# A change to a kernel

A Trainium2 kernel in raw Bass. Each change is traced through the code before it is run; then its result is given, and at the end why.

## The inputs

From the reference program:

~~~python
D_MODEL = 1024
BATCH = 1
SEQ = 512
DEPTH = 1
CHUNK = 64
EPS = 1e-6
NEG_INF = -1e30
SSD_EXPAND = 2
D_SSD = SSD_EXPAND * D_MODEL
SSD_HEAD_DIM = 64
SSD_HEADS = D_SSD // SSD_HEAD_DIM
SSD_GROUPS = 4
SSD_STATE = 128
CONV_K = 4
CONV_DIM = D_SSD + 2 * SSD_GROUPS * SSD_STATE
ATTN_HEAD_DIM = 64
ATTN_HEADS = D_MODEL // ATTN_HEAD_DIM
ATTN_KV_HEADS = 4
ROPE_DIM = ATTN_HEAD_DIM // 4
ROPE_THETA = 500000.0
IDX_HEADS = 8
IDX_DIM = 64
DSA_MAX_TOPK = 256
QBLOCK = 128
IN_SIZES = (D_SSD, CONV_DIM, SSD_HEADS,
            ATTN_HEADS * ATTN_HEAD_DIM, ATTN_KV_HEADS * ATTN_HEAD_DIM, ATTN_KV_HEADS * ATTN_HEAD_DIM,
            IDX_HEADS * IDX_DIM, IDX_DIM, IDX_HEADS,
            D_MODEL, D_MODEL)
IN_DIM = sum(IN_SIZES)
PEER_HEADS = 8
PEER_TOPK = 16
N_KEYS = 128
N_EXPERTS = N_KEYS * N_KEYS
PEER_DKEY = 128
PEER_BLOCK = 128
kernel_name = "hybrid_ssd_dsa_peer_adaln_block"
~~~

The reference program's inputs, by name, type and shape:

~~~text
x: float32 [1, 512, 1024]
c: float32 [1, 1024]
positions: int32 [1, 512]
w_ada: float32 [1, 1024, 6144]
b_ada: float32 [1, 6144]
g_norm1: float32 [1, 1024]
g_norm2: float32 [1, 1024]
w_in: float32 [1, 1024, 9320]
conv_w: float32 [1, 4, 3072]
conv_b: float32 [1, 3072]
dt_bias: float32 [1, 32]
a_log: float32 [1, 32]
d_skip: float32 [1, 32]
g_ssd: float32 [1, 2048]
q_norm_g: float32 [1, 64]
k_norm_g: float32 [1, 64]
w_ssd_br: float32 [1, 2048, 1024]
w_attn_br: float32 [1, 1024, 1024]
w_out: float32 [1, 1024, 1024]
w_peer_q: float32 [1, 1024, 1024]
peer_subkeys: float32 [1, 8, 2, 128, 64]
peer_u: float32 [1, 16384, 1024]
peer_v: float32 [1, 16384, 1024]
~~~

## The kernel

This version passes the check below. Parts that the changes do not touch are left out, as marked.

~~~python
from contextlib import ExitStack
import numpy as np
import concourse.bass as bass
from concourse import mybir
P = 128
T, D = 512, 1024
NT, NK = T // P, D // P
CHUNK = 64
EPS = 1e-6
NEG = -1e30
SSD_H, SSD_P, SSD_G, SSD_N = 32, 64, 4, 128
D_SSD = SSD_H * SSD_P
NY = D_SSD // P
NX = (D_SSD + 2 * SSD_G * SSD_N) // P
CONV_K = 4
AH, KVH, DH = 16, 4, 64
IH = 8
TOPK = 128
ROT = 8
ROPE_THETA = 500000.0
PH, PK, NKEYS = 8, 16, 128
C_Z, C_XBC, C_DT = 0, 2048, 5120
C_Q, C_K, C_QI, C_KI, C_G = 5152, 6176, 6688, 7200, 7272
NSMALL = SSD_H + 64 + IH
CW = 512
GT = 8
NG = NKEYS // GT
TC = 32
NTC = T // TC
NUP = NKEYS
ROUTE = 12
# ... lines 32 to 35 left out
TWO_PI = 2 * np.pi
# ... lines 37 to 39 left out
MAGIC = 12582912.0
PI_F = 3.1415925
class Steps:
    def __init__(self, eng, sem):
        self.eng, self.sem, self.n, self.off = eng, sem, 0, 0
    def __call__(self, ins):
        ins.then_inc(self.sem, 1)
        self.n += 1
        return ins
    def wait(self):
        self.eng.wait_ge(self.sem, self.n + self.off)
    def enter(self, i, per):
        self.start, self.per, self.off = self.n, per, i * per
    def leave(self, count):
        assert self.n - self.start == self.per, (self.n - self.start, self.per)
        self.n, self.off = self.start + self.per * count, 0
class Section:
    def __init__(self, before, blocks, units):
        self.blocks, self.units = blocks, units
        self.u0 = before.u1 if before else 0
        self.b0 = before.b1 if before else 0
        self.p0 = before.p1 if before else 0
        self.u1 = self.u0 + blocks * units
        self.b1 = self.b0 + blocks
        self.p1 = self.p0 + blocks * (units - 1)
# ... lines 65 to 77 left out
def build(nc, A, stop=99):
    F, R, U32, I32 = mybir.dt.float32, mybir.dt.float32r, mybir.dt.uint32, mybir.dt.int32
    ALU, ACT, AX = mybir.AluOpType, mybir.ActivationFunctionType, mybir.AxisListType
    SMALL, QI, KV, Q, Z, GATES, XBC, BR_S, BR_A, OUT, PQ = sections()
    PU0 = PQ.u1
    NMID = Z.blocks + GATES.blocks
    S0 = Z.u0
    BASE = 16512
    KB = 1024
    def at(name, shape, dt, kb):
        return nc.alloc_sbuf_tensor_at(name, shape, dt, offset=BASE + int(kb * KB))
    xT = at("xT", [P, NK, T], F, 0)
    hTh = at("hTh", [P, NK, T], R, 16)
    hTl = at("hTl", [P, NK, T], R, 32)
# ... lines 92 to 95 left out
    def const(name, shape, dt=F):
        n = 4 * int(np.prod(shape[1:]))
        t = nc.alloc_sbuf_tensor_at(name, shape, dt, offset=BASE + cpos[0])
        cpos[0] += (n + 31) // 32 * 32
        assert cpos[0] <= 88 * KB, name
        return t
# ... lines 102 to 106 left out
    mod = const("mod", [P, 48])
# ... lines 108 to 112 left out
    a2 = const("a2", [P, NK])
# ... lines 114 to 126 left out
    acs = const("acs", [P, NT, SSD_H])
# ... lines 128 to 165 left out
    cum = at("cum", [P, T], F, R0 + 72)
    selm = at("selm", [P, T], F, R0 + 74)
    asm = at("asm", [P, 3, AH], F, R0 + 89)
    tk8 = at("tk8", [P, 16], F, R0 + 90)
    attnT = at("attnT", [P, NK, T], F, R0 + 48)
    st = at("st", [P, D_SSD], F, 16)
    seg = at("seg", [P, SSD_H, P], F, 24)
    zc = at("zc", [P, D_SSD], F, 40)
    cbm = at("cbm", [P, SSD_G, P], F, R0 + 64)
    btok = at("btok", [P, SSD_G, P], F, R0 + 66)
    ytmp = at("ytmp", [P, T], F, R0 + 68)
    xd = at("xd", [P, D_SSD], F, R0 + 72)
    xsk = at("xsk", [P, D_SSD], F, R0 + 80)
# ... lines 179 to 181 left out
    ssm = at("ssm", [P, 6, SSD_H], F, R0 + 106)
# ... lines 183 to 193 left out
    hf2 = at("hf2", [P, NK, T], F, R0 + 16)
    rms2 = at("rms2", [P, 2, T], F, R0 + 64)
# ... lines 196 to 220 left out
    z_d = nc.dram_tensor("z_scratch", (NT, P, D_SSD), F, kind="Internal").ap()
    g_d = nc.dram_tensor("gates_scratch", (16, P, T), F, kind="Internal").ap()
    acs_d = nc.dram_tensor("acs_scratch", (SSD_H, T), F, kind="Internal").ap()
    a_d = nc.dram_tensor("activations_scratch", (NUP, P, T), F, kind="Internal").ap()
    w_d = nc.dram_tensor("expert_gates_scratch", (NTC, P, NKEYS * TC), F, kind="Internal").ap()
    ctx = ExitStack()
    with ctx:
        bank = [ctx.enter_context(nc.psum_tensor(f"bank{i}", [P, 512], F)) for i in range(8)]
        def sem(name):
            return ctx.enter_context(nc.semaphore(name))
# ... lines 231 to 242 left out
        h_made, h_hi, h_ready = sem("h_made"), sem("h_hi"), sem("h_ready")
# ... lines 244 to 249 left out
        rl_used, s_done, neg_max = sem("rl_used"), sem("s_done"), sem("neg_max")
        exp_done, pt_done, pt_evac = sem("exp_done"), sem("pt_done"), sem("pt_evac")
        pv_done, o_ready, ot_done = sem("pv_done"), sem("o_ready"), sem("ot_done")
        attn_ready, dt_in, sp_exp = sem("attn_ready"), sem("dt_in"), sem("sp_exp")
        sp_ln, sp_relu, ad_done = sem("sp_ln"), sem("sp_relu"), sem("ad_done")
        acs_done, acs_cp, acsT_tp = sem("acs_done"), sem("acs_cp"), sem("acsT_tp")
        acsT_ready, acsd_out, seg_in = sem("acsT_ready"), sem("acsd_out"), sem("seg_in")
        z_in, xp_done, b_done = sem("z_in"), sem("xp_done"), sem("b_done")
        b_copied, cb_done, alast_done = sem("b_copied"), sem("cb_done"), sem("alast_done")
        decay_done, segmin_done, segexp_done = sem("decay_done"), sem("segmin_done"), sem("segexp_done")
        m_ready, yo_done, y_used = sem("m_ready"), sem("yo_done"), sem("y_used")
        qk_hi, qk_split, x_again = sem("qk_hi"), sem("qk_split"), sem("x_again")
        xd_done, xdd_done, st_decayed = sem("xd_done"), sem("xdd_done"), sem("st_decayed")
# ... lines 263 to 281 left out
        def last_unit_waits(eng, s, b, j):
            if j == 1:
                if not (isinstance(b, int) and s.b0 + b == 0):
                    eng.wait_ge(acc_done, 4 * s.b0 + b * 4)
            else:
                n = s.p0 + b * (s.units - 1) + max(j - 1, 0)
                if not (isinstance(n, int) and n == 0):
                    eng.wait_ge(unit_used, n)
        def src_n(src):
            return int(np.prod(src.shape[1:]))
        def first_units(sp):
            sp.dma_start(raw[:, 0, 0:2 * NSMALL].rearrange("p (a c) -> p a c", a=2),
                         A["w_small"][0:256, :].rearrange("(a p) c -> p a c", a=2)).then_inc(raw_full[0], 16)
        def expert_free(eng, n, r=0):
            if isinstance(r, int) and n + r < 2:
                if n + r == 0:
                    eng.wait_ge(unit_used, PQ.p1)
                else:
                    eng.wait_ge(acc_done, 4 * PQ.b1)
            else:
                eng.wait_ge(up_done, r + (n - 1))
        def down_free(eng, n, r=0):
            if isinstance(r, int) and n + r < 2:
                eng.wait_ge(up_done, NUP - 1 + n + r)
            else:
                eng.wait_ge(down_done, r + (n - 1))
        def picks_evac(i):
            nc.scalar.wait_ge(selT_tp, i + 1)
            nc.scalar.activation(selT[:, :, i * P:(i + 1) * P],
                                 bank[4][:, 0:3 * P].rearrange("p (a t) -> p a t", a=3), ACT.Copy).then_inc(selT_done, 1)
        BR_S_free0 = BR_S.b0 - NMID
        h_pair = (hTh, hTl)
        sb = (4, 5, 0)
        yb = (6, 0)
        def out_t(pe, i):
            pe.wait_ge(o_ready, 2 * i + 2)
            for b in range(2):
                if i:
                    pe.wait_ge(attn_ready, 2 * i)
                for f in range(4):
                    ins = pe.transpose(bank[1 + b][:, f * P:(f + 1) * P], otok[:, (4 * b + f) * P:(4 * b + f + 1) * P], ident[:])
                ins.then_inc(ot_done, 1)
        def picks_t(pe, i):
            pe.wait_ge(sel_ready, i + 1)
            if i:
                pe.wait_ge(selT_done, i)
            for e in range(3):
                ins = pe.transpose(bank[4][:, e * P:(e + 1) * P], sel[:, e], ident[:])
            ins.then_inc(selT_tp, 1)
        @block.sync
        def _(sp):
# ... lines 333 to 347 left out
            def load(src, s, b, j):
                if s.u0 < S0 or s is Z and isinstance(b, int):
                    if s is not SMALL:
                        sp.wait_ge(lo_done, s.u0 + j - 3 + b * s.units)
                else:
                    sp.wait_ge(pool_split, s.u0 - S0 + j - 3 + b * s.units)
                sp.dma_start(raw[:, j % 4, 0:src_n(src)]
                             .rearrange("p (a c) -> p a c", a=2), src).then_inc(raw_full[j % 4], 16)
            def unit_src(w, c0, n, j):
                return w[256 * j:256 * j + 256, c0:c0 + n].rearrange("(a p) c -> p a c", a=2)
# ... lines 358 to 395 left out
            for m in range(NK):
                sp.wait_ge(out_made, m + 1)
                sp.dma_start(A["out"][m * P:(m + 1) * P, :], xT[:, m, :]).then_inc(out_done, 16)
            sp.wait_ge(out_done, 16 * NK)
        @block.gpsimd
        def _(pool):
# ... lines 402 to 416 left out
            def load_ada(n):
                k, c = n // 2, n % 2
                pool.dma_start(adap[:, c], wa[k, :, 2048 * (c + 1):2048 * (c + 2)]).then_inc(adap_in[c], 16)
# ... lines 420 to 442 left out
            def pool_lo(n, r=0):
                pool.wait_ge(hi_done, r + (S0 + n + 1))
                pool.tensor_tensor(wlo[:, n % 2], raw[:, n % 4], whi[:, n % 2].bitcast(F),
                                   ALU.subtract).then_inc(pool_split, 1)
            pool_lo(0)
            for n in range(NMID):
# ... lines 449 to 452 left out
                if n == 1:
                    pool.wait_ge(acsT_ready, 1)
                    pool.dma_start(acs_d, acsT[:]).then_inc(acsd_out, 16)
            for k in range(2):
                pool.wait_ge(stg_out[k], 16 * NMID // 2)
            pool.wait_ge(acsd_out, 16)
            with pool.Fori(0, XBC.blocks) as b:
                for j in range(1, 5):
                    pool_lo(XBC.u0 - S0 + j, b * 4)
            if stop <= 2:
                return
            pool.wait_ge(acc_done, 4 * XBC.b1)
            for i in range(NT):
                if i:
                    pool.wait_ge(y_used, SSD_G * i)
                pool.dma_start(seg[:], acs_d[:, i * P:(i + 1) * P].partition_broadcast(P)).then_inc(seg_in, 16)
                pool.dma_start(zc[:], z_d[i]).then_inc(z_in, 16)
                if i == NT - 1:
                    continue
                pool.wait_ge(decay_done, i + 1)
                pool.wait_ge(xd_done, i + 1)
                pool.tensor_tensor(xdd[:].rearrange("p (h d) -> p h d", d=SSD_P),
                                   xd[:].rearrange("p (h d) -> p h d", d=SSD_P),
                                   ssm[:, 1].unsqueeze(2).to_broadcast([P, SSD_H, SSD_P]), ALU.mult).then_inc(xdd_done, 1)
                pool.wait_ge(yo_done, SSD_G * i + SSD_G)
                pool.tensor_tensor(st[:].rearrange("p (h d) -> p h d", d=SSD_P),
                                   st[:].rearrange("p (h d) -> p h d", d=SSD_P),
                                   ssm[:, 2].unsqueeze(2).to_broadcast([P, SSD_H, SSD_P]), ALU.mult).then_inc(st_decayed, 1)
                if i == 0:
                    pool.dma_start(xT[:], A["xT"].rearrange("(k p) t -> p k t", p=P)).then_inc(x_again, 16)
            if stop <= 3:
                return
            def load_gate(n):
                if n >= 2:
                    pool.wait_ge(gate_used, n - 1)
                pool.dma_start(gring[:, n % 2], g_d[n]).then_inc(gate_in[n % 2], 16)
# ... lines 489 to 501 left out
            if stop <= 4:
                return
            pool.wait_ge(h_ready, 2 * NK)
            step(pool.memset(skbd[:], 0.0))
            step.wait()
# ... lines 507 to 510 left out
            def up_lo(n, r=0):
                pool_lo(PU0 - S0 + n, r)
            wv = w_d.rearrange("c p (g n) -> p c g n", n=GT * TC)
            av = a_d.rearrange("(g e) p t -> g p e t", e=GT)
            def load_activations(g):
                pool.dma_start(ain[:], av[bass.ds(g, 1)].rearrange("o p e t -> p (o e) t")).then_inc(ain_in, 16)
            def load_gates(g):
                pool.dma_start(gg[:].rearrange("p c e t -> p c (e t)"),
                               wv[:, :, bass.ds(g, 1), :].rearrange("p c o n -> p c (o n)")).then_inc(gg_in, 16)
# ... lines 520 to 545 left out
        def _(act):
            step = Steps(act, act_step)
            def hi(s, b, j):
                u = s.u0 + j + b * s.units
                act.wait_ge(raw_full[j % 4], 16 * (s.u0 // 4 + j // 4 + 1) + b * (4 * s.units))
                last_unit_waits(act, s, b, j)
                n = 2 * NSMALL if s is SMALL else 1024
                act.activation(whi[:, j % 2, 0:n], raw[:, j % 4, 0:n], ACT.Copy).then_inc(hi_done, 1)
            def hi_next(s, b, nxt, is_last):
                if is_last:
                    if nxt is not None:
                        hi(nxt, 0, 0)
                else:
                    hi(s, b + 1, 0)
# ... lines 560 to 572 left out
            def evac(s, b, t, dst, src, func=ACT.Copy, wait=True, free=True):
                if wait:
                    act.wait_ge(acc_done, 4 * s.b0 + t + 1 + b * 4)
                ins = act.activation(dst, src, func)
                if free:
                    ins.then_inc(acc_free, 1)
                return ins
# ... lines 580 to 602 left out
            def staged(s, b, func, n, is_last, nxt):
                for j in range(1, 4):
                    hi(s, b, j)
                hi_next(s, b, nxt, is_last)
                if n >= 2:
                    act.wait_ge(stg_out[n % 2], 16 * (n // 2))
                for t in range(4):
                    act.wait_ge(acc_done, 4 * s.b0 + t + 1 + b * 4)
                    act.activation(stg[:, n % 2, t], bank[t][:], func).then_inc(stg_full, 1)
            def mid_block(n):
                if n < Z.blocks:
                    staged(Z, n, ACT.Silu, n, n == Z.blocks - 1, GATES)
                else:
                    staged(GATES, n - Z.blocks, ACT.Sigmoid, n, n == NMID - 1, XBC)
# ... lines 617 to 647 left out
            for n in range(2, NMID):
                mid_block(n)
                if n == 2:
                    for m in range(6):
                        act.activation(qTh[:, m], qT[:, m], ACT.Copy).then_inc(qk_hi, 1)
                if n == 3:
                    for m in range(6, 8):
                        act.activation(qTh[:, m], qT[:, m], ACT.Copy).then_inc(qk_hi, 1)
                    for m in range(4):
                        act.activation(kTh[:, m], kT[:, m], ACT.Copy).then_inc(qk_hi, 1)
            def attn_out(i):
                for b in range(2):
                    act.wait_ge(ot_done, 2 * i + b + 1)
                    act.activation(attnT[:, 4 * b:4 * b + 4, i * P:(i + 1) * P],
                                   bank[1 + b][:].rearrange("p (f t) -> p f t", f=4), ACT.Copy).then_inc(attn_ready, 1)
            for i in range(NT):
                nk = P * (i + 1)
# ... lines 665 to 676 left out
            def xbc_block(b, first, is_last):
                for j in range(1 if first else 2, 4):
                    hi(XBC, b, j)
                hi_next(XBC, b, BR_S, is_last)
                for t in range(4):
                    act.wait_ge(acc_done, 4 * XBC.b0 + t + 1 + b * 4)
                    if not first:
                        act.wait_ge(conv_done, b * 4 + (t - 3))
                    act.activation(craw[:, t], bank[t][:], ACT.Copy).then_inc(acc_free, 1)
                if not is_last:
                    hi(XBC, b + 1, 1)
            def silus(b):
                for t in range(4):
                    act.wait_ge(conv_done, b * 4 + (t + 1))
                    act.activation(xbc[:, bass.ds(b * 4 + t, 1), :], cacc[:, t:t + 1], ACT.Silu).then_inc(silu_done, 1)
# ... lines 692 to 702 left out
            for i in range(NT):
                act.wait_ge(b_done, i + 1)
                act.activation(btok[:].rearrange("p g n -> p (g n)"), bank[4][:], ACT.Copy).then_inc(b_copied, 1)
                act.wait_ge(alast_done, i + 1)
                step(act.activation(ssm[:, 1], ssm[:, 1], ACT.Exp))
                act.activation(ssm[:, 2], ssm[:, 0], ACT.Exp).then_inc(decay_done, 1)
                for g in range(SSD_G):
                    act.wait_ge(segmin_done, SSD_G * i + g + 1)
                    act.activation(seg[:, 8 * g:8 * g + 8], seg[:, 8 * g:8 * g + 8], ACT.Exp).then_inc(segexp_done, 1)
                for g in range(SSD_G):
                    act.wait_ge(y_used, SSD_G * i + g + 1)
                    step.wait()
                    step(act.activation(ysq[:], yt[:, 512 * g:512 * g + 512], ACT.Square, accum_out=ssm[:, 3, g:g + 1]))
                step.wait()
                act.sem_inc(ysq_done, 1)
                act.wait_ge(yn_done, 2 * i + 1)
                act.activation(ssm[:, 4, 0:4], ssm[:, 4, 0:4], ACT.Sqrt).then_inc(yrt_done, 1)
                for b in range(2):
                    act.wait_ge(yt_done, 4 * i + b + 1)
# ... lines 722 to 731 left out
            for k in range(NY):
                if k == 0:
                    act.wait_ge(y_done, 8 * NT)
                act.activation(yh[:, k], xbc[:, k], ACT.Copy).then_inc(y_hi, 1)
            act.wait_ge(y_split, NY)
            for k in range(NK):
                act.activation(ah[:, k], attnT[:, k], ACT.Copy).then_inc(a_split_hi, 1)
            def section_hi(s, nxt, between=None):
                for b in range(s.blocks):
                    for j in range(1, s.units):
                        hi(s, b, j)
                    hi_next(s, b, nxt, b == s.blocks - 1)
                    if between:
                        between(b)
            section_hi(BR_S, BR_A)
            def merged_hi(b):
                for t in range(4):
                    m = 4 * b + t
                    act.wait_ge(mg_done, m + 1)
                    act.activation(mh[:, m], mg[:, m], ACT.Copy).then_inc(m_hi, 1)
            section_hi(BR_A, OUT, merged_hi)
            section_hi(OUT, PQ)
            for k in range(NK):
                act.wait_ge(x1_done, k + 1)
                act.activation(sq2[:, k], xT[:, k], ACT.Square).then_inc(sq_done, 1)
            act.wait_ge(ms_done, 2)
            act.activation(rms2[:, 1], rms2[:, 0], ACT.Sqrt).then_inc(rt_done, 1)
            for k in range(NK):
                act.wait_ge(h_made, NK + k + 1)
                act.activation(hTh[:, k], hf2[:, k], ACT.Copy).then_inc(h_hi, 1)
            for b in range(PQ.blocks):
                for j in range(1, 4):
                    hi(PQ, b, j)
                if b == 0:
                    hi(PQ, 1, 0)
                elif stop > 4:
                    act.wait_ge(raw_full[0], 16 * (PU0 // 4 + 1))
                    act.wait_ge(unit_used, PQ.p1)
                    act.activation(whi[:, 0], raw[:, 0], ACT.Copy).then_inc(hi_done, 1)
                for t in range(4):
                    act.wait_ge(acc_done, 4 * (PQ.b0 + b) + t + 1)
                    act.activation(pqT[:, 4 * b + t], bank[t][:], ACT.Copy).then_inc(acc_free, 1)
            if stop <= 4:
                return
            for n in range(4 * NT):
                act.wait_ge(sc_done, n + 1)
                act.activation(sc[:, n // 4, 2 * (n % 4):2 * (n % 4) + 2].rearrange("p h a n -> p (h a n)"),
                               bank[2 + n % 2][:], ACT.Copy).then_inc(sc_full, 1)
            av = a_d.rearrange("(c j) p t -> j c p t", j=4)
            def up_hi(n, r=0):
                act.wait_ge(raw_full[n % 4], 16 * (PU0 // 4 + n // 4 + 1) + r * 4)
                expert_free(act, n, r)
                act.activation(whi[:, n % 2], raw[:, n % 4], ACT.Copy).then_inc(hi_done, 1)
            def down_hi(n, r=0):
                act.wait_ge(raw_full[n % 4], 16 * ((PU0 + NUP) // 4 + n // 4 + 1) + r * 4)
                down_free(act, n, r)
                act.activation(whi[:, n % 2], raw[:, n % 4], ACT.Copy).then_inc(hi_done, 1)
            def up_unit(n, c=0, is_last=False, first=False):
                r = c * 4
                act.wait_ge(up_done, r + (n + 1))
                if is_last:
                    down_hi(n + 2 - NUP)
                else:
                    up_hi(n + 2, r)
                if not first:
                    act.wait_ge(spilled[n % 2], 16 * (n // 2) + r * 8)
                act.activation(gel[:, n % 2], bank[n % 2][:], ACT.Gelu).then_inc(gelu_done, 1)
                act.wait_ge(gelu_done, r + (n + 1))
                act.dma_start(av[n % 4][bass.ds(c + n // 4, 1)].rearrange("o p t -> p (o t)"), gel[:, n % 2]).then_inc(spilled[n % 2], 16)
            def act_part(g, t, par):
                act.wait_ge(gated, g * GT + (t + 1))
                act.activation(ach[:, par, t], ain[:, t], ACT.Copy).then_inc(act_hi, 1)
            up_hi(1)
            for i in range(NT):
# ... lines 806 to 811 left out
                act.wait_ge(sub_done, i + 1)
                act.activation(sv[:], sv[:], ACT.Exp).then_inc(gexp_done, 1)
                if i:
                    picks_evac(i - 1)
# ... lines 816 to 818 left out
            act.wait_ge(selT_done, NT)
            act.activation(ghl[:, 0], selT[:, 2], ACT.Copy).then_inc(ghl_hi, 1)
            wpair = w_d.rearrange("(c k) p n -> c k p n", k=2)
            def gate_evac(c, n, first):
# ... lines 823 to 848 left out
            def down_group(g, par, first, is_last):
                for m in range(GT):
                    if not (is_last and m >= GT - 2):
                        down_hi(par * GT + m + 2, (g - par) * GT)
                    if m >= 4 and not is_last:
                        if m == 4 and not first:
                            act.wait_ge(down_done, g * GT)
                        for t in (2 * (m - 4), 2 * (m - 4) + 1):
                            act_part(g + 1, t, 1 - par)
# ... lines 858 to 865 left out
        def _(dve):
            step = Steps(dve, dve_step)
            def do(ins):
                step(ins)
                step.wait()
            def lo(s, b, j):
                dve.wait_ge(hi_done, s.u0 + j + 1 + b * s.units)
                n = 2 * NSMALL if s is SMALL else 1024
                dve.tensor_tensor(wlo[:, j % 2, 0:n], raw[:, j % 4, 0:n], whi[:, j % 2, 0:n].bitcast(F),
                                  ALU.subtract).then_inc(lo_done, 1)
            def lo_next(s, b, nxt, is_last):
                if is_last:
                    if nxt is not None:
                        lo(nxt, 0, 0)
                else:
                    lo(s, b + 1, 0)
# ... lines 882 to 1040 left out
            for m in range(12):
                dve.wait_ge(qk_hi, m + 1)
                x, xh, xl = (a[:, m % 8] for a in ((qT, qTh, qTl) if m < 8 else (kT, kTh, kTl)))
                dve.tensor_tensor(xl, x, xh.bitcast(F), ALU.subtract).then_inc(qk_split, 1)
            def pt_copy(n):
                i = n // AH
                nk = P * (i + 1)
                dve.wait_ge(pt_done, n + 1)
                if n >= 2:
                    dve.wait_ge(pv_done, n - 1)
                dve.tensor_copy(pts[:, n % 2, 0:nk], bank[6][:, 0:nk]).then_inc(pt_evac, 1)
            for i in range(NT):
                nk = P * (i + 1)
                for h in range(AH):
                    n = AH * i + h
                    dve.wait_ge(s_done, n + 1)
                    if n >= 3:
                        dve.wait_ge(exp_done, n - 2)
# ... lines 1059 to 1061 left out
                    if h == 0 and i:
                        dve.wait_ge(exp_done, n)
                    dve.tensor_scalar(asm[:, 0, h:h + 1], asm[:, 2, h:h + 1], -1.0, None, ALU.mult).then_inc(neg_max, 1)
                    if h >= 2:
                        pt_copy(n - 2)
                pt_copy(AH * i + AH - 2)
                pt_copy(AH * i + AH - 1)
                dve.wait_ge(exp_done, AH * i + AH)
                do(dve.reciprocal(asm[:, 2], asm[:, 1]))
                dve.wait_ge(pv_done, AH * i + AH)
                if i:
                    dve.wait_ge(ot_done, 2 * i)
# ... lines 1074 to 1079 left out
            def conv(b, t, first):
                m = b * 4 + t
                cw = [convw[:].rearrange("p m k -> p (m k)")[:, bass.ds(m * CONV_K + k, 1)] for k in range(CONV_K)]
                dve.wait_ge(acc_free, 4 * (XBC.b0 - NMID) + 1 + m)
                if not first:
                    dve.wait_ge(silu_done, m - 3)
                do(dve.tensor_scalar(cacc[:, t], craw[:, t], cw[3], convb[:, bass.ds(m, 1)], ALU.mult, ALU.add))
                for k in range(1, CONV_K):
                    ins = dve.scalar_tensor_tensor(cacc[:, t, k:], craw[:, t, 0:T - k], cw[3 - k], cacc[:, t, k:],
                                                   ALU.mult, ALU.add)
                    if k < CONV_K - 1:
                        do(ins)
                    else:
                        ins.then_inc(conv_done, 1)
            for t in range(4):
                conv(0, t, True)
            with dve.Fori(1, XBC.blocks) as b:
                step.enter(b - 1, 12)
                for t in range(4):
                    conv(b, t, False)
                step.leave(XBC.blocks - 1)
            if stop <= 2:
                return
            dve.wait_ge(silu_done, NX)
            do(dve.memset(st[:], 0.0))
            def bc(x, n=SSD_P):
                return x.unsqueeze(2).to_broadcast([P, x.shape[1], n])
            for i in range(NT):
                dve.wait_ge(seg_in, 16 * (i + 1))
                do(dve.tensor_copy(ssm[:, 0], seg[:, :, P - 1]))
                dve.tensor_tensor(ssm[:, 1], ssm[:, 0], acs[:, i], ALU.subtract).then_inc(alast_done, 1)
                for h in range(SSD_H):
                    ins = dve.tensor_scalar(seg[:, h], seg[:, h], acs[:, i, h:h + 1], 0.0, ALU.subtract, ALU.min)
                    if h % 8 == 7:
                        ins.then_inc(segmin_done, 1)
                    else:
                        step(ins)
                for b in range(4):
                    dve.wait_ge(xp_done, 4 * i + b + 1)
                    pv_ = bank[b][:].rearrange("p (h d) -> p h d", d=SSD_P)
                    step(dve.tensor_tensor(xd[:, 512 * b:512 * b + 512].rearrange("p (h d) -> p h d", d=SSD_P), pv_,
                                           bc(dt[:, i, 8 * b:8 * b + 8]), ALU.mult))
                    step(dve.tensor_tensor(xsk[:, 512 * b:512 * b + 512].rearrange("p (h d) -> p h d", d=SSD_P), pv_,
                                           bc(dskip[:, 8 * b:8 * b + 8]), ALU.mult))
                step.wait()
                dve.sem_inc(xd_done, 1)
                dve.wait_ge(cb_done, i + 1)
                do(dve.tensor_tensor(cbm[:], bank[5][:].rearrange("p (g l) -> p g l", g=SSD_G),
                                     tri[:].unsqueeze(1).to_broadcast([P, SSD_G, P]), ALU.mult))
                for g in range(SSD_G):
                    dve.wait_ge(segexp_done, SSD_G * i + g + 1)
                    dve.tensor_tensor(seg[:, 8 * g:8 * g + 8], seg[:, 8 * g:8 * g + 8],
                                      cbm[:, g].unsqueeze(1).to_broadcast([P, 8, P]), ALU.mult).then_inc(m_ready, 1)
                dve.wait_ge(z_in, 16 * (i + 1))
                for g in range(SSD_G):
                    c = slice(512 * g, 512 * g + 512)
                    dve.wait_ge(yo_done, SSD_G * i + g + 1)
                    if i:
                        do(dve.tensor_tensor(ytmp[:].rearrange("p (h d) -> p h d", d=SSD_P),
# ... lines 1139 to 1142 left out
                    dve.tensor_tensor(yt[:, c], yt[:, c], zc[:, c], ALU.mult).then_inc(y_used, 1)
                dve.wait_ge(yo_done, SSD_G * i + SSD_G)
                if i < NT - 1:
                    dve.wait_ge(st_decayed, i + 1)
                    for g in range(SSD_G):
                        c = slice(512 * g, 512 * g + 512)
                        dve.wait_ge(st_mm, SSD_G * i + g + 1)
                        dve.tensor_tensor(st[:, c], st[:, c], bank[4 + g % 2][:], ALU.add).then_inc(st_used, 1)
                dve.wait_ge(ysq_done, i + 1)
                dve.tensor_scalar(ssm[:, 4, 0:4], ssm[:, 3, 0:4], 1.0 / 512, EPS, ALU.mult, ALU.add).then_inc(yn_done, 1)
                dve.wait_ge(yrt_done, i + 1)
                do(dve.reciprocal(ssm[:, 5, 0:4], ssm[:, 4, 0:4]))
                for g in range(SSD_G):
                    c = slice(512 * g, 512 * g + 512)
                    step(dve.tensor_scalar(yt[:, c], yt[:, c], ssm[:, 5, g:g + 1], None, ALU.mult))
                step.wait()
                dve.sem_inc(yn_done, 1)
                for b in range(2, 4):
                    dve.wait_ge(yt_done, 4 * i + b + 1)
                    for f in range(4):
                        m = 4 * b + f
                        ins = dve.tensor_scalar(xbc[:, m, i * P:(i + 1) * P], bank[b][:, f * P:(f + 1) * P],
                                                gssd[:, m:m + 1], None, ALU.mult)
                        if f % 2 == 1:
# ... lines 1167 to 1171 left out
            for k in range(NY):
                dve.wait_ge(y_hi, k + 1)
                if k == 0:
                    dve.wait_ge(y_done, 8 * NT)
                dve.tensor_tensor(yl[:, k], xbc[:, k], yh[:, k].bitcast(F), ALU.subtract).then_inc(y_split, 1)
            for k in range(NK):
                dve.wait_ge(a_split_hi, k + 1)
                dve.tensor_tensor(al[:, k], attnT[:, k], ah[:, k].bitcast(F), ALU.subtract).then_inc(a_split, 1)
            def evacuate(s, after):
                for m in range(4 * s.blocks):
                    dve.wait_ge(acc_done, 4 * s.b0 + m + 1)
                    after(m, m % 4)
            def ssd_gate(m, t):
                dve.wait_ge(gate_in[m % 2], 16 * (m // 2 + 1))
                dve.tensor_tensor(mg[:, m], bank[t][:], gring[:, m % 2], ALU.mult).then_inc(acc_free, 1)
                dve.wait_ge(acc_free, 4 * BR_S_free0 + m + 1)
                dve.sem_inc(gate_used, 1)
            def merged_lo(m):
                dve.wait_ge(m_hi, m + 1)
                dve.wait_ge(a_split, NK)
                dve.tensor_tensor(ml[:, m], mg[:, m], mh[:, m].bitcast(F), ALU.subtract).then_inc(m_split, 1)
            def attn_gate(m, t):
                dve.wait_ge(gate_in[m % 2], 16 * (NK // 2 + m // 2 + 1))
                if m:
                    dve.wait_ge(mg_done, m)
                dve.tensor_tensor(mtmp[:], bank[t][:], gring[:, m % 2], ALU.mult).then_inc(acc_free, 1)
                dve.wait_ge(acc_free, 4 * BR_S_free0 + NK + m + 1)
                dve.sem_inc(gate_used, 1)
                dve.tensor_tensor(mg[:, m], mg[:, m], mtmp[:], ALU.add).then_inc(mg_done, 1)
                if m:
                    merged_lo(m - 1)
            def residual(m, t):
                dve.scalar_tensor_tensor(xT[:, m], bank[t][:], mod[:, 16 + m:17 + m], xT[:, m], ALU.mult,
                                         ALU.add).then_inc(acc_free, 1)
                dve.wait_ge(acc_free, 4 * BR_S_free0 + 2 * NK + m + 1)
                dve.sem_inc(x1_done, 1)
            evacuate(BR_S, ssd_gate)
            evacuate(BR_A, attn_gate)
            merged_lo(NK - 1)
            dve.wait_ge(x_again, 16)
            evacuate(OUT, residual)
            dve.wait_ge(ssq_done, 2)
            dve.tensor_scalar(rms2[:, 0], bank[5][:], 1.0 / D, EPS, ALU.mult, ALU.add).then_inc(ms_done, 1)
            dve.wait_ge(rt_done, 2)
            do(dve.reciprocal(rms2[:, 0], rms2[:, 1]))
            for k in range(NK):
                do(dve.tensor_tensor(hf2[:, k], xT[:, k], rms2[:, 0], ALU.mult))
                dve.tensor_scalar(hf2[:, k], hf2[:, k], a2[:, k:k + 1], mod[:, 24 + k:25 + k], ALU.mult,
                                  ALU.add).then_inc(h_made, 1)
                if k:
                    dve.wait_ge(h_hi, NK + k)
                    dve.tensor_tensor(hTl[:, k - 1], hf2[:, k - 1], hTh[:, k - 1].bitcast(F), ALU.subtract).then_inc(h_ready, 1)
            dve.wait_ge(h_hi, 2 * NK)
            dve.tensor_tensor(hTl[:, NK - 1], hf2[:, NK - 1], hTh[:, NK - 1].bitcast(F), ALU.subtract).then_inc(h_ready, 1)
            if stop <= 4:
                return
            for i in range(NT):
                dve.wait_ge(sc_full, 4 * i + 4)
                for h in range(PH):
                    for e in range(2):
# ... lines 1232 to 1254 left out
                dve.tensor_tensor(sv[:], sv[:], gsm[:, 0].unsqueeze(2).to_broadcast([P, PH, PK]),
                                  ALU.subtract).then_inc(sub_done, 1)
                step(dve.tensor_scalar(cab[:, 0], ci[:], 4, None, ALU.logical_shift_right))
                step(dve.tensor_scalar(cab[:, 1], ci[:], 15, None, ALU.bitwise_and))
# ... lines 1259 to 1300 left out
            def gate_tiles(g, ts, par):
                for t in ts:
                    dve.tensor_tensor(ain[:, t].rearrange("p (c t) -> p c t", t=TC),
                                      ain[:, t].rearrange("p (c t) -> p c t", t=TC), gg[:, :, t, :],
                                      ALU.mult).then_inc(gated, 1)
                for t in ts:
                    dve.wait_ge(act_hi, g * GT + (t + 1))
                    dve.tensor_tensor(acl[:, par, t], ain[:, t], ach[:, par, t].bitcast(F), ALU.subtract).then_inc(act_ready, 1)
# ... lines 1309 to 1313 left out
            def down_lo(n, r=0):
                dve.wait_ge(hi_done, r + (PU0 + NUP + n + 1))
                dve.tensor_tensor(wlo[:, n % 2], raw[:, n % 4], whi[:, n % 2].bitcast(F), ALU.subtract).then_inc(lo_done, 1)
# ... lines 1317 to 1344 left out
        def _(pe):
# ... lines 1346 to 1407 left out
            def mid_product(n):
                if n < Z.blocks:
                    product(Z, n, True, h_pair)
                else:
                    product(GATES, n - Z.blocks, False, h_pair)
# ... lines 1413 to 1444 left out
            def weights_t(n):
                i = n // AH
                pe.wait_ge(exp_done, n + 1)
                if n >= 1:
                    pe.wait_ge(pt_evac, n)
                for kt in range(i + 1):
                    ins = pe.transpose(bank[6][:, kt * P:(kt + 1) * P], pe_[:, n % 3, kt * P:(kt + 1) * P], ident[:])
                ins.then_inc(pt_done, 1)
            def values(n):
                i, h = n // AH, n % AH
                pe.wait_ge(pt_evac, n + 1)
                if h == 0 and i:
                    pe.wait_ge(o_ready, 2 * i)
                o = bank[7 if h < 8 else 3][:, (h % 8) * DH:(h % 8 + 1) * DH]
                g = h // (AH // KVH)
                for kt in range(i + 1):
                    ins = pe.matmul(o, pts[:, n % 2, kt * P:(kt + 1) * P], vt[:, kt, g * DH:(g + 1) * DH],
                                    start=(kt == 0), stop=(kt == i))
                ins.then_inc(pv_done, 1)
# ... lines 1464 to 1466 left out
            for i in range(NT):
                nk = P * (i + 1)
                for h in range(AH):
# ... lines 1470 to 1473 left out
                    for e, (q_, k_) in enumerate(((qTh, kTh), (qTh, kTl), (qTl, kTh))):
                        ins = pe.matmul(bank[sb[n % 3]][:, 0:nk], q_[o:o + 64, h // 2, i * P:(i + 1) * P],
                                        k_[o:o + 64, h // (AH // KVH), 0:nk], start=(e == 0), stop=(e == 2))
                    ins.then_inc(s_done, 1)
                    if n >= 2 and not (h == 1 and i):
                        weights_t(n - 2)
# ... lines 1480 to 1498 left out
            for i in range(NT):
# ... lines 1500 to 1508 left out
                if i:
                    pe.wait_ge(st_used, SSD_G * i)
                for g in range(SSD_G):
                    ins = pe.transpose(bank[4][:, g * P:(g + 1) * P], xbc[:, NY + g, cols], ident[:])
# ... lines 1513 to 1517 left out
                for g in range(SSD_G):
# ... lines 1519 to 1521 left out
                    if i or g >= 2:
                        pe.wait_ge(y_used, SSD_G * i + g - 1)
                    if i:
                        pe.matmul(bank[yb[g % 2]][:], xbc[:, NY + SSD_G + g, cols], st[:, c], start=True, stop=True)
                    pe.wait_ge(m_ready, SSD_G * i + g + 1)
                    for q in range(8):
                        hh = 8 * g + q
                        ins = pe.matmul(bank[yb[g % 2] + 1][:, q * SSD_P:(q + 1) * SSD_P], seg[:, hh],
                                        xd[:, hh * SSD_P:(hh + 1) * SSD_P], start=True, stop=True)
                    ins.then_inc(yo_done, 1)
                if i < NT - 1:
                    pe.wait_ge(b_copied, i + 1)
                    pe.wait_ge(xdd_done, i + 1)
                    for g in range(SSD_G):
                        if g >= 2:
                            pe.wait_ge(st_used, SSD_G * i + g - 1)
                        pe.matmul(bank[4 + g % 2][:], btok[:, g], xdd[:, 512 * g:512 * g + 512], start=True,
                                  stop=True).then_inc(st_mm, 1)
# ... lines 1540 to 1548 left out
            for b in range(2):
                product(BR_S, b, False, (yh, yl), rhs_wait=with_wait(y_split, 0) if b == 0 else None)
            for b in range(2):
                product(BR_A, b, False, (ah, al), rhs_wait=with_wait(a_split, 0) if b == 0 else None)
            for b in range(2):
                product(OUT, b, False, (mh, ml), rhs_wait=with_wait(m_split, 0) if b == 0 else None)
            for k in range(NK):
                pe.wait_ge(sq_done, NK + k + 1)
                ins = pe.matmul(bank[5][:], ones[:], sq2[:, k], start=(k == 0), stop=(k == NK - 1))
            ins.then_inc(ssq_done, 1)
            for b in range(2):
                product(PQ, b, False, h_pair, rhs_wait=with_wait(h_ready, NK) if b == 0 else None)
            if stop <= 4:
                return
            pe.wait_ge(sk_in, 32)
            pe.wait_ge(acc_free, 4 * (PQ.b1 - 8))
            for n in range(4 * NT):
# ... lines 1566 to 1572 left out
                ins.then_inc(sc_done, 1)
            def three_pass(o, slot, xh, xl, wait=None):
                for k in range(NK):
                    if wait:
                        wait(k)
                    wh, wl = whi[:, slot, k * P:(k + 1) * P], wlo[:, slot, k * P:(k + 1) * P]
                    for q, (x, y) in enumerate(((wh, xh(k)), (wh, xl(k)), (wl, xh(k)))):
                        ins = pe.matmul(o[:], x, y, start=(k == 0 and q == 0), stop=(k == NK - 1 and q == 2))
                return ins
            def up_unit(n, r=0, first=False):
                pe.wait_ge(pool_split, r + (PU0 - S0 + n + 1))
                if not first:
                    pe.wait_ge(gelu_done, r + (n - 1))
                three_pass(bank[n % 2], n % 2, lambda k: hTh[:, k], lambda k: hTl[:, k]).then_inc(up_done, 1)
            def gate_banks(c, n, first):
                for q in range(2):
                    i = 2 * n + q
                    pe.wait_ge(oh_made, c * 16 + (i + 1))
                    if not (first and i < 4):
                        pe.wait_ge(w_evac, c * 16 + (i - 3))
                    for k in range(4):
                        s = (4 * i + k) % 16
                        for e in range(2):
                            ins = pe.matmul(bank[4 + i % 4][:, k * P:(k + 1) * P], oh2[:, s], oh1[:, s, e],
                                            start=(e == 0), stop=(e == 1))
                    ins.then_inc(w_done, 1)
# ... lines 1599 to 1621 left out
            def down_group(g, par, first):
                for m in range(GT):
                    pe.wait_ge(lo_done, g * GT + (S0 + m + 1))
                    if first and m < 2:
                        pe.wait_ge(sc_full, 4 * NT)
                    else:
                        pe.wait_ge(added, g * GT + (m - 1))
                    three_pass(bank[2 + m % 2], m % 2, lambda k: ach[:, par, k], lambda k: acl[:, par, k],
                               (lambda k: pe.wait_ge(act_ready, g * GT + (k + 1))) if m == 0 else None
                               ).then_inc(down_done, 1)
# ... lines 1632 to 1636 left out
IN_NAMES = ("xT", "cT", "pos", "w_ada", "b_ada", "g1", "g2", "w_in", "w_small", "conv_w", "conv_b", "dt_bias",
# ... lines 1638 to 1656 left out
def kernel(**inputs):
    import concourse.bacc as bacc
    from concourse.bass_utils import run_bass_kernel_spmd
    arrays = lay_out(inputs)
    nc = bacc.Bacc("TRN2", target_bir_lowering=False, num_devices=1)
    aps = {n: nc.dram_tensor(n, arrays[n].shape, mybir.dt.from_np(arrays[n].dtype), kind="ExternalInput").ap()
           for n in IN_NAMES}
    aps["out"] = nc.dram_tensor("out", (D, T), mybir.dt.float32, kind="ExternalOutput").ap()
    build(nc, aps)
    r = run_bass_kernel_spmd(nc, [arrays], core_ids=[0])
    return np.ascontiguousarray(r.results[0]["out"].T)[None]
~~~

## The check

Each version is built for the chip and then run in the instruction-level simulator with its race detector on. The run must end, and the outputs must be finite and agree with the reference within bounds. A version can fail by a data race, a semaphore race, a deadlock, NaN or inf, wrong values, a read of memory that it has not written, or a refusal by the build. The simulator fills memory that was never written with NaN and refuses most reads of bytes that still belong to an earlier tile.

## Change 1, to the kernel above

~~~diff
--- before.py
+++ after.py
@@ -169,7 +169,8 @@
     tk8 = at("tk8", [P, 16], F, R0 + 90)
     attnT = at("attnT", [P, NK, T], F, R0 + 48)
     st = at("st", [P, D_SSD], F, 16)
-    seg = at("seg", [P, SSD_H, P], F, 24)
+    segs = (at("seg0", [P, SSD_H, P], F, 0),
+            at("seg1", [P, SSD_H, P], F, 24))
     zc = at("zc", [P, D_SSD], F, 40)
     cbm = at("cbm", [P, SSD_G, P], F, R0 + 64)
     btok = at("btok", [P, SSD_G, P], F, R0 + 66)
@@ -456,6 +457,10 @@
             for k in range(2):
                 pool.wait_ge(stg_out[k], 16 * NMID // 2)
             pool.wait_ge(acsd_out, 16)
+            def load_seg(i):
+                pool.dma_start(segs[i % 2][:], acs_d[:, i * P:(i + 1) * P].partition_broadcast(P)).then_inc(seg_in, 16)
+            pool.wait_ge(s_done, AH * NT)
+            load_seg(0)
             with pool.Fori(0, XBC.blocks) as b:
                 for j in range(1, 5):
                     pool_lo(XBC.u0 - S0 + j, b * 4)
@@ -465,8 +470,10 @@
             for i in range(NT):
                 if i:
                     pool.wait_ge(y_used, SSD_G * i)
-                pool.dma_start(seg[:], acs_d[:, i * P:(i + 1) * P].partition_broadcast(P)).then_inc(seg_in, 16)
                 pool.dma_start(zc[:], z_d[i]).then_inc(z_in, 16)
+                if i == 0:
+                    pool.wait_ge(seg_in, 16)
+                    load_seg(1)
                 if i == NT - 1:
                     continue
                 pool.wait_ge(decay_done, i + 1)
@@ -478,7 +485,9 @@
                 pool.tensor_tensor(st[:].rearrange("p (h d) -> p h d", d=SSD_P),
                                    st[:].rearrange("p (h d) -> p h d", d=SSD_P),
                                    ssm[:, 2].unsqueeze(2).to_broadcast([P, SSD_H, SSD_P]), ALU.mult).then_inc(st_decayed, 1)
-                if i == 0:
+                if i + 2 < NT:
+                    load_seg(i + 2)
+                else:
                     pool.dma_start(xT[:], A["xT"].rearrange("(k p) t -> p k t", p=P)).then_inc(x_again, 16)
             if stop <= 3:
                 return
@@ -708,7 +717,7 @@
                 act.activation(ssm[:, 2], ssm[:, 0], ACT.Exp).then_inc(decay_done, 1)
                 for g in range(SSD_G):
                     act.wait_ge(segmin_done, SSD_G * i + g + 1)
-                    act.activation(seg[:, 8 * g:8 * g + 8], seg[:, 8 * g:8 * g + 8], ACT.Exp).then_inc(segexp_done, 1)
+                    act.activation(segs[i % 2][:, 8 * g:8 * g + 8], segs[i % 2][:, 8 * g:8 * g + 8], ACT.Exp).then_inc(segexp_done, 1)
                 for g in range(SSD_G):
                     act.wait_ge(y_used, SSD_G * i + g + 1)
                     step.wait()
@@ -758,7 +767,7 @@
             act.activation(rms2[:, 1], rms2[:, 0], ACT.Sqrt).then_inc(rt_done, 1)
             for k in range(NK):
                 act.wait_ge(h_made, NK + k + 1)
-                act.activation(hTh[:, k], hf2[:, k], ACT.Copy).then_inc(h_hi, 1)
+                act.activation(hTh[:, k], hf2[:, k], ACT.Identity, bias=mod[:, 24 + k:25 + k]).then_inc(h_hi, 1)
             for b in range(PQ.blocks):
                 for j in range(1, 4):
                     hi(PQ, b, j)
@@ -1091,6 +1100,25 @@
                         do(ins)
                     else:
                         ins.then_inc(conv_done, 1)
+            def seg_head(i):
+                if i is None:
+                    return
+                dve.wait_ge(seg_in, 16 * (i + 1))
+                do(dve.tensor_copy(ssm[:, 0], segs[i % 2][:, :, P - 1]))
+                dve.tensor_tensor(ssm[:, 1], ssm[:, 0], acs[:, i], ALU.subtract).then_inc(alast_done, 1)
+            def seg_min(i, g):
+                if i is None:
+                    return
+                for h in range(8 * g, 8 * g + 8):
+                    ins = dve.tensor_scalar(segs[i % 2][:, h], segs[i % 2][:, h], acs[:, i, h:h + 1], 0.0,
+                                            ALU.subtract, ALU.min)
+                    if h % 8 == 7:
+                        ins.then_inc(segmin_done, 1)
+                    else:
+                        step(ins)
+            seg_head(0)
+            for g in range(SSD_G):
+                seg_min(0, g)
             for t in range(4):
                 conv(0, t, True)
             with dve.Fori(1, XBC.blocks) as b:
@@ -1105,15 +1133,7 @@
             def bc(x, n=SSD_P):
                 return x.unsqueeze(2).to_broadcast([P, x.shape[1], n])
             for i in range(NT):
-                dve.wait_ge(seg_in, 16 * (i + 1))
-                do(dve.tensor_copy(ssm[:, 0], seg[:, :, P - 1]))
-                dve.tensor_tensor(ssm[:, 1], ssm[:, 0], acs[:, i], ALU.subtract).then_inc(alast_done, 1)
-                for h in range(SSD_H):
-                    ins = dve.tensor_scalar(seg[:, h], seg[:, h], acs[:, i, h:h + 1], 0.0, ALU.subtract, ALU.min)
-                    if h % 8 == 7:
-                        ins.then_inc(segmin_done, 1)
-                    else:
-                        step(ins)
+                nxt = i + 1 if i < NT - 1 else None
                 for b in range(4):
                     dve.wait_ge(xp_done, 4 * i + b + 1)
                     pv_ = bank[b][:].rearrange("p (h d) -> p h d", d=SSD_P)
@@ -1128,7 +1148,7 @@
                                      tri[:].unsqueeze(1).to_broadcast([P, SSD_G, P]), ALU.mult))
                 for g in range(SSD_G):
                     dve.wait_ge(segexp_done, SSD_G * i + g + 1)
-                    dve.tensor_tensor(seg[:, 8 * g:8 * g + 8], seg[:, 8 * g:8 * g + 8],
+                    dve.tensor_tensor(segs[i % 2][:, 8 * g:8 * g + 8], segs[i % 2][:, 8 * g:8 * g + 8],
                                       cbm[:, g].unsqueeze(1).to_broadcast([P, 8, P]), ALU.mult).then_inc(m_ready, 1)
                 dve.wait_ge(z_in, 16 * (i + 1))
                 for g in range(SSD_G):
@@ -1148,8 +1168,11 @@
                         c = slice(512 * g, 512 * g + 512)
                         dve.wait_ge(st_mm, SSD_G * i + g + 1)
                         dve.tensor_tensor(st[:, c], st[:, c], bank[4 + g % 2][:], ALU.add).then_inc(st_used, 1)
+                seg_head(nxt)
+                seg_min(nxt, 0)
                 dve.wait_ge(ysq_done, i + 1)
                 dve.tensor_scalar(ssm[:, 4, 0:4], ssm[:, 3, 0:4], 1.0 / 512, EPS, ALU.mult, ALU.add).then_inc(yn_done, 1)
+                seg_min(nxt, 1)
                 dve.wait_ge(yrt_done, i + 1)
                 do(dve.reciprocal(ssm[:, 5, 0:4], ssm[:, 4, 0:4]))
                 for g in range(SSD_G):
@@ -1157,6 +1180,8 @@
                     step(dve.tensor_scalar(yt[:, c], yt[:, c], ssm[:, 5, g:g + 1], None, ALU.mult))
                 step.wait()
                 dve.sem_inc(yn_done, 1)
+                seg_min(nxt, 2)
+                seg_min(nxt, 3)
                 for b in range(2, 4):
                     dve.wait_ge(yt_done, 4 * i + b + 1)
                     for f in range(4):
@@ -1210,19 +1235,20 @@
             merged_lo(NK - 1)
             dve.wait_ge(x_again, 16)
             evacuate(OUT, residual)
+            def h2_lo(k):
+                dve.wait_ge(h_hi, NK + k + 1)
+                dve.scalar_tensor_tensor(hTl[:, k], hf2[:, k], mod[:, 24 + k:25 + k], hTh[:, k].bitcast(F), ALU.add,
+                                         ALU.subtract).then_inc(h_ready, 1)
             dve.wait_ge(ssq_done, 2)
             dve.tensor_scalar(rms2[:, 0], bank[5][:], 1.0 / D, EPS, ALU.mult, ALU.add).then_inc(ms_done, 1)
             dve.wait_ge(rt_done, 2)
             do(dve.reciprocal(rms2[:, 0], rms2[:, 1]))
             for k in range(NK):
-                do(dve.tensor_tensor(hf2[:, k], xT[:, k], rms2[:, 0], ALU.mult))
-                dve.tensor_scalar(hf2[:, k], hf2[:, k], a2[:, k:k + 1], mod[:, 24 + k:25 + k], ALU.mult,
-                                  ALU.add).then_inc(h_made, 1)
+                dve.scalar_tensor_tensor(hf2[:, k], xT[:, k], a2[:, k:k + 1], rms2[:, 0], ALU.mult,
+                                         ALU.mult).then_inc(h_made, 1)
                 if k:
-                    dve.wait_ge(h_hi, NK + k)
-                    dve.tensor_tensor(hTl[:, k - 1], hf2[:, k - 1], hTh[:, k - 1].bitcast(F), ALU.subtract).then_inc(h_ready, 1)
-            dve.wait_ge(h_hi, 2 * NK)
-            dve.tensor_tensor(hTl[:, NK - 1], hf2[:, NK - 1], hTh[:, NK - 1].bitcast(F), ALU.subtract).then_inc(h_ready, 1)
+                    h2_lo(k - 1)
+            h2_lo(NK - 1)
             if stop <= 4:
                 return
             for i in range(NT):
@@ -1526,7 +1552,7 @@
                     pe.wait_ge(m_ready, SSD_G * i + g + 1)
                     for q in range(8):
                         hh = 8 * g + q
-                        ins = pe.matmul(bank[yb[g % 2] + 1][:, q * SSD_P:(q + 1) * SSD_P], seg[:, hh],
+                        ins = pe.matmul(bank[yb[g % 2] + 1][:, q * SSD_P:(q + 1) * SSD_P], segs[i % 2][:, hh],
                                         xd[:, hh * SSD_P:(hh + 1) * SSD_P], start=True, stop=True)
                     ins.then_inc(yo_done, 1)
                 if i < NT - 1:
~~~

### Trace

1. The diff, hunk by hunk.
 - Tiles: `seg` (24 KB) becomes `segs`, with seg0 at 0..16 KB (where `xT` lies) and seg1 at 24..40 KB.
 - Pool, before the XBC loop: `load_seg` is defined, a wait on `s_done` is added, and `load_seg(0)` is issued.
 - Pool, chunk loop: the per-chunk load goes; at i=0 there is a `seg_in` 16 wait and `load_seg(1)`.
 - Pool, chunk end: `load_seg(i + 2)`, or the `xT` reload.
 - ACT: Exp on `segs[i % 2]`; `hTh` by Identity with a bias from `mod`.
 - DVE: `seg_head`/`seg_min` for chunk 0 go before the convolution, and those for chunk i+1 go inside chunk i; the mask multiply is renamed.
 - DVE: `hf2` becomes one fused operation, and `h2_lo` adds the bias.
 - PE: reads `segs[i % 2]`.

2. Pool trips with NT = 4.
 Before the chunks: wait `s_done` 64, then load 0 into segs[0].
 i=0: z load, wait `seg_in` 16, load 1 into segs[1], wait `decay_done` 1, `xd_done` 1, `yo_done` 4, then load 2 into segs[0].
 i=1: wait `y_used` 4, `decay_done` 2, `xd_done` 2, `yo_done` 8, then load 3 into segs[1].
 i=2: wait `yo_done` 12, then the `xT` reload. i=3: `continue`. Four seg loads and one `xT` load are issued, so the totals `seg_in` 64 and `x_again` 16 are reached.

3. Does load 2 overwrite segs[0] while chunk 0 uses it? The last reader is the PE matmul over `segs[i % 2][:, hh]`, whose fourth group brings `yo_done` to 4. PE waited for `m_ready` 4, which follows DVE's multiply, which waited for `segexp_done` 4, which follows `segmin_done`. All accesses precede `pool.wait_ge(yo_done, SSD_G * i + SSD_G)`. The same chain at 8 protects segs[1], and at 12 protects segs[0] against the `xT` reload.

4. Is the first load into 0..16 KB safe? The initial x and possibly attention operands occupy it, but the tile table there is left out. The added `pool.wait_ge(s_done, AH * NT)` orders the load after the last score matmul. seg1 lies over `hTh`/`hTl`, and `load_seg(1)` stands after `acc_done` 4 * XBC.b1, when the XBC products that read them are complete. No conflict is seen in the printed lines.

5. Can the new pool wait deadlock? `s_done` 64 needs the attention path on PE, ACT and DVE, and Pool's Z and GATES work, which stands before the new wait. The XBC `pool_lo` calls come after attention. DVE's `seg_head(0)` needs only load 0, whose source is ordered by `acsd_out`. ACT reaches `alast_done` 1 after its XBC work, and DVE does not wait on ACT in `seg_min(0, g)`. No cycle.

6. Does `seg_head(nxt)` overwrite `ssm` too early? At i=0 it writes `ssm[:, 0]` and `ssm[:, 1]` for chunk 1. Pool reads `ssm[:, 1]` for `xdd`; DVE has waited `st_mm` 4, PE's matmul having waited `xdd_done` 1. ACT reads `ssm[:, 0]` before `decay_done` 1, which pool awaited before `st_decayed` 1, which DVE awaited. Chunk 1's ACT write to `ssm[:, 2]` follows `alast_done` 2, also after `st_decayed` 1. Chunks 1 and 2 repeat this; at i=3 `nxt` is None. Whether `ssm` overlaps the convolution tiles at the early chunk-0 write cannot be told, since their addresses are left out.

7. Are the counts of the moved DVE work right? `alast_done` rises once per chunk, and `segmin_done` four times per chunk in order. The extra `step` increments (1 + 28) of chunk 0 come before `step.enter`, so the 12 steps per convolution trip are unchanged. `seg_min(nxt, 1)` stands between `yn_done` and `yrt_done`; ACT needs nothing from it for `yrt_done`. These close.

8. Who orders the increments on `seg_in`? In the old code the load of chunk i+1 followed `y_used` 4*(i+1), and DVE had consumed `seg_in` 16*(i+1) before that. At most one load was ever outstanding. That ordering goes away with the removed line. The new waits are `pool.wait_ge(seg_in, 16)` before load 1, and on DVE `dve.wait_ge(seg_in, 16 * (i + 1))`.

9. Test load 1 against load 2. After load 1 pool waits for `decay_done` 1, `xd_done` 1 and `yo_done` 4. `decay_done` 1 rests on `alast_done` 1, which rests on `seg_in` 16 only. `xd_done` 1 rests on `xp_done`. `yo_done` 4 rests on `m_ready` 4, all chunk 0. Does anything on that chain wait for 32? The only wait for 32 is `seg_head(1)`, which sits after `st_used` in chunk 0, itself after `st_decayed` 1 and `st_mm`. Nothing makes pool wait for it before `load_seg(2)`. So load 2 may be issued with load 1 still in flight.

10. What may follow? Both raise `seg_in` by up to 16. With 16 from load 0, partial increments of loads 1 and 2 can total 16, and DVE's wait for 32 passes before segs[1] is whole. The Trainium skill's page on DMA states this case: two DMAs in flight sharing one semaphore let a wait pass before the earlier has landed, and one queue does not order their completion. Being on one Pool queue therefore does not close it.

11. Load 2 against load 3: at i=1 `decay_done` 2 rests on `seg_in` 32, and `yo_done` 8 again only on chunk 1. The wait for 48 is `seg_head(2)`, which comes after `st_decayed` 2, so load 3 is likewise not ordered after DVE's wait for that count. Load 0 against load 1 is closed by the explicit wait for 16.

12. The normalization. `hf2 = (xT * a2) * rms2`, then ACT writes Identity(hf2 + mod) to `hTh`, and `h2_lo` forms (hf2 + mod) − hTh. The sum is the same as before. `h_made` orders ACT after DVE's write; `h_hi` NK+k+1 orders `h2_lo(k)`; `rms2` is covered by `do`. The `[P, 1]` bias and scalars are in SBUF and legal on their engines. Last trip k=7 ends with `h2_lo(7)`, giving `h_ready` 2*NK. Sound.

13. Weighing. Buffer reuse, `ssm` and the new normalization close on quoted waits. The one fault is in the semaphore: loads 1 and 2 share `seg_in` with no wait on it between them. Chunk 0's work may in practice outlast load 1, so values could come out right, but the ordering is missing on every schedule, and the race detector is on. The forecast is a semaphore race at DVE's wait for `seg_in` 32. The remaining doubt is whether the detector takes the slack in time, or one queue, as enough.

Verdict before the run: it fails with a semaphore race (chance of passing: 24 in 100).

### Result

The version failed with a semaphore race.

~~~text
SemaphoreRace: DVE (I-5000) waits for semaphore $170 seg_in >= 32, which can be met by Pool (I-936) (incremented it to 32) and also by Pool (I-942) (incremented it to 48): on hardware the wait may pass after either.
~~~

## Trying a fix

Steps 9 and 10 found it. DVE's `dve.wait_ge(seg_in, 16 * (i + 1))` at i = 1 wants 32; Pool's I-936 is load 1 (to 32) and I-942 is load 2 (to 48), unordered between them. Pool is to await `16 * (i + 2)` before each later load.

~~~diff
--- before.py
+++ after.py
@@ -487,4 +487,5 @@
                                    ssm[:, 2].unsqueeze(2).to_broadcast([P, SSD_H, SSD_P]), ALU.mult).then_inc(st_decayed, 1)
                 if i + 2 < NT:
+                    pool.wait_ge(seg_in, 16 * (i + 2))
                     load_seg(i + 2)
                 else:
~~~

Pool now waits for 32 before load 2 and 48 before load 3, so each uncounted increment follows the increments that DVE's wait counts. Each new wait needs only loads already issued, so it adds no deadlock, and the total stays 64. Two seg tiles and the early load remain. The residual risk is a hidden fault: the early `ssm` write or segs[0] may overlap a tile whose address is left out, or the new normalization may fail. Chance of passing: 83 in 100.

The patched version passed the check.

The run confirms that the two added waits remove the reported race and that no other fault shows in the check; the patched version was not run on a chip. It cures the fault: Pool awaits each seg load's completion before it issues the next. It gives up only the overlap of two seg loads in flight, and the second tile and early loads stay. One semaphore for each of the two seg tiles would also order the increments and would keep that overlap, since load i + 2 follows `yo_done` of chunk i and so DVE's wait for load i. No run tested the normalization hunk alone.

## Why change 1 failed

A wait for a count is safe from an increment it did not count when that increment is ordered after the wait, or after the increments it counted. Before the change `pool.wait_ge(y_used, SSD_G * i)` supplied the first form, since DVE had by then consumed the previous load's count.

A chip could be harmed: the DMA page of the Trainium skill says that with two DMAs in flight on one semaphore, a wait can pass before the earlier has landed. That would give stale `segs[1]`; not run.

The trace in hindsight. The forecast was right. Steps 8 to 10 decided it and hold. The message names only the first pair of loads; the patch puts a wait on `seg_in` between the second pair of step 11 as well. Step 12 misplaces `h2_lo(7)`, which stands after the loop (the trip k=7 calls `h2_lo(6)`), and its count of 2*NK holds. Step 4 rested on left-out tile addresses, as did part of step 6; the patched version keeps the same tiles and early chunk-0 work, so the simulator finds no conflict there. The doubt in step 13, whether one queue or slack in time satisfies the detector, is settled: it does not.

To carry over. When DMA loads are prefetched earlier onto one semaphore, check that the issuer of each load has waited for the previous load's count, or for something that follows the consumer's wait on it; otherwise give each in-flight slot its own semaphore.
